# A change to a kernel

A Trainium2 kernel in raw Bass. Each change is traced through the code before it is run; then its result is given, and at the end why.

## The inputs

From the reference program:

~~~python
D_MODEL = 1024
BATCH = 1
SEQ = 256
DEPTH = 2
N_META = 16
D_MIX = D_MODEL
POOL_WIDTH = D_MIX // 4
POOL_WINDOWS = (2, 4, 8, 16)
POOL_GROUP = POOL_WIDTH // len(POOL_WINDOWS)
CONV_WIDTH = D_MIX // 4
CONV_K = 3
GLA_WIDTH = D_MIX // 2
GLA_HEADS = 4
GLA_DV = GLA_WIDTH // GLA_HEADS
GLA_DK = GLA_DV // 2
GLA_KW = GLA_HEADS * GLA_DK
GLA_GATE_RANK = 16
GLA_TAU = 16.0
GLA_CHUNK = 64
D_FF = 2816
FFN_RESID = 0.5
EPS = 1e-6
PROJ_SIZES = (POOL_WIDTH, CONV_WIDTH, CONV_WIDTH, CONV_WIDTH, GLA_KW, GLA_KW, GLA_WIDTH, GLA_GATE_RANK, GLA_WIDTH)
D_PROJ = sum(PROJ_SIZES)
kernel_name = 'hymba_pool_conv_gla_macaron_block'
_drawn_inputs = setup_inputs
def setup_inputs(seed: int = 0) -> dict:
    key = jax.random.key(seed)
    ks = jax.random.split(key, 22)
    f32 = jnp.float32
    nrm = lambda k, shape, s: jax.random.normal(k, shape, f32) * s
    gain = lambda k, shape: 1.0 + 0.02 * jax.random.normal(k, shape, f32)
    return {
        'x': nrm(ks[0], (BATCH, SEQ, D_MODEL), 1.0),
        'meta': nrm(ks[1], (N_META, D_MODEL), 1.0),
        'ffn1_pre': gain(ks[2], (DEPTH, D_MODEL)),
        'ffn1_post': gain(ks[3], (DEPTH, D_MODEL)),
        'ffn1_wg': nrm(ks[4], (DEPTH, D_MODEL, D_FF), D_MODEL ** -0.5),
        'ffn1_wu': nrm(ks[5], (DEPTH, D_MODEL, D_FF), D_MODEL ** -0.5),
        'ffn1_wd': nrm(ks[6], (DEPTH, D_FF, D_MODEL), D_FF ** -0.5),
        'mix_pre': gain(ks[7], (DEPTH, D_MODEL)),
        'mix_post': gain(ks[8], (DEPTH, D_MODEL)),
        'w_in': nrm(ks[9], (DEPTH, D_MODEL, D_PROJ), D_MODEL ** -0.5),
        'pool_w': nrm(ks[10], (DEPTH, len(POOL_WINDOWS), POOL_GROUP, POOL_GROUP), POOL_GROUP ** -0.5),
        'pool_scale': gain(ks[11], (DEPTH, POOL_WIDTH)),
        'conv_w': nrm(ks[12], (DEPTH, CONV_K, CONV_WIDTH), CONV_K ** -0.5),
        'gla_w2': nrm(ks[13], (DEPTH, GLA_GATE_RANK, GLA_KW), GLA_GATE_RANK ** -0.5),
        'gla_b2': nrm(ks[14], (DEPTH, GLA_KW), 0.01),
        'gla_norm': gain(ks[15], (DEPTH, GLA_WIDTH)),
        'w_out': nrm(ks[16], (DEPTH, D_MIX, D_MODEL), D_MIX ** -0.5),
        'ffn2_pre': gain(ks[17], (DEPTH, D_MODEL)),
        'ffn2_post': gain(ks[18], (DEPTH, D_MODEL)),
        'ffn2_wg': nrm(ks[19], (DEPTH, D_MODEL, D_FF), D_MODEL ** -0.5),
        'ffn2_wu': nrm(ks[20], (DEPTH, D_MODEL, D_FF), D_MODEL ** -0.5),
        'ffn2_wd': nrm(ks[21], (DEPTH, D_FF, D_MODEL), D_FF ** -0.5),
    }
def setup_inputs(seed=0):
    import zlib
    import numpy as np
    out = dict(_drawn_inputs(seed))
    spreads = {}
    factors = {'ffn1_post': 3.232,
     'mix_post': 2.691,
     'pool_scale': 12.181,
     'gla_b2': 8.0,
     'gla_norm': 13.593,
     'ffn2_pre': 4.072,
     'ffn2_post': 16.417}
    for name, (base, spread) in spreads.items():
        noise = np.random.default_rng([zlib.crc32(name.encode()), seed]).standard_normal(out[name].shape)
        drawn = base * np.exp(spread * noise) if base else spread * noise
        out[name] = __import__('jax').numpy.asarray(drawn.astype(out[name].dtype))
    for name, factor in factors.items():
        out[name] = (out[name] * factor).astype(out[name].dtype)
    return out
~~~

## The kernel

This version passes the check below. Parts that the changes do not touch are left out, as marked.

~~~python
from contextlib import ExitStack
import numpy as np
import concourse.bass as bass
from concourse import mybir
ALU = mybir.AluOpType
ACT = mybir.ActivationFunctionType
F32 = mybir.dt.float32
F32R = mybir.dt.float32r
I32 = mybir.dt.int32
U32 = mybir.dt.uint32
P = 128
NMETA = 16
D = 1024
KT = D // P
FF = 2816
FT = FF // P
GROUPS = FT // 2
HEADS = 4
EPS = 1e-6
RING = 4
UNIT = 2048
DOWN_K = (6, 6, 5, 5)
MAGIC = 1595932649.0
NEWTON = ((1.6819105, 0.70394764), (1.5000005, 0.50000016))
LOG_DECAY_MIN = -50.0
MIX_UNITS = 15
LATE = 4
WARM_START, WARM_BOUNDARY = 11, 6
C_QK = 1024
PROJ = (("glow", 2048, 128), ("v0", 1536, 256), ("pool", 0, 256), ("v1", 1792, 256), ("cb", 256, 256),
        ("cc", 512, 256), ("cu", 768, 256), ("g0", 2064, 256), ("g1", 2320, 256))
OUT = {name: n + 1 for n, name in enumerate(("glow", "qk", "v0", "pool", "v1", "cb", "cc", "cu", "g0", "g1"))}
EVACS = len(OUT)
JOB_BANK = (4, 4, 0, 0, 0, 4, 0, 4)
POOL_WINDOWS = (2, 4, 8, 16)
BASE = 4
LEVELS = (8, 16)
MASKED = 1 + len(LEVELS)
JOBS = MASKED + 5
# ... lines 40 to 53 left out
def trunk(nc, x, meta, ffn1_pre, ffn1_post, ffn1_wg, ffn1_wu, ffn1_wd, mix_pre, mix_post, w_in,
          pool_w, pool_scale, conv_w, gla_w2, gla_b2, gla_norm, w_out,
          ffn2_pre, ffn2_post, ffn2_wg, ffn2_wu, ffn2_wd, consts, out):
    SEQ = x.shape[1]
    T = SEQ + NMETA
    DEPTH = w_in.shape[0]
    TAIL = T - 2 * P
    FFN_UNITS = 2 * GROUPS + 4 * len(DOWN_K)
    phases = []
    u0 = 0
# ... lines 64 to 73 left out
    NB = len(phases)
    def weights(ph):
        wg, wu, wd = (ffn1_wg, ffn1_wu, ffn1_wd) if ph["kind"] == "ffn1" else (ffn2_wg, ffn2_wu, ffn2_wd)
        tiled = lambda w: w[ph["layer"]].rearrange("(k p) n -> p k n", p=P)
        return tiled(wg), tiled(wu), tiled(wd)
    ctx = ExitStack()
    with ctx:
        def sb(name, shape, dt=F32):
            return ctx.enter_context(nc.sbuf_tensor(name, shape, dt))
        def sem(name):
            return ctx.enter_context(nc.semaphore(name))
        h = sb("h", [P, KT, T])
        x_hi = sb("x_hi", [P, KT, T], F32R)
        x_lo = sb("x_lo", [P, KT, T], F32R)
        f = sb("f", [P, KT, T])
        raw = sb("raw", [P, RING, UNIT])
        w_hi = sb("w_hi", [P, RING, UNIT], F32R)
        w_lo = sb("w_lo", [P, RING, UNIT], F32R)
# ... lines 92 to 107 left out
        def mask(n, rows):
            at = P + 2 * T + n * P
            return cst[0:rows, at:at + rows].bitcast(U32)
        ffn_floats = 2 * FT * T + 8 * T
        PAD = 16
# ... lines 113 to 118 left out
        def place(name, shape, dt=F32):
            n = 4 * int(np.prod(shape[1:]))
            t = nc.alloc_sbuf_tensor_at(name, shape, dt, offset=arena_at + laid[0])
            laid[0] += n
            assert laid[0] <= arena_bytes, (name, laid[0], arena_bytes)
            return t
# ... lines 125 to 128 left out
        laid[0] = 0
        x_tok = place("x_tok", [P, 2, D])
        meta_tok = place("meta_tok", [NMETA, D])
        par_rows = place("par_rows", [P, P])
        out_tok = place("out_tok", [P, 2, D])
# ... lines 134 to 153 left out
        y_tmp = sq_new
        inv_dec = lt
        c_b = lt
        y_head = v
        f_flat = f[:, :, :].rearrange("p k t -> p (k t)")
        n_win = 2 * (PAD + T)
        pool_in, win_a, win_b = (f_flat[:, i * n_win:(i + 1) * n_win].rearrange("p (a t) -> p a t", a=2)
                                 for i in range(3))
        ps = ctx.enter_context(nc.psum_tensor("ps", [P, 8, 512], F32))
        raw_in = [sem(f"raw_in{i}") for i in range(RING)]
        unit_hi = sem("unit_hi")
        unit_lo = sem("unit_lo")
        unit_used = sem("unit_used")
        ident_in = sem("ident_in")
        gain_in = sem("gain_in")
        par_in = sem("par_in")
        masks_in = sem("masks_in")
        mix_in = sem("mix_in")
        x_in = sem("x_in")
        zeroed = sem("zeroed")
        ones_set = sem("ones_set")
        ends_tr = sem("ends_tr")
        staged = [sem(f"staged{i}") for i in range(4)]
        par_ready = sem("par_ready")
        h_ready = sem("h_ready")
        xh_ready = sem("xh_ready")
        xl_ready = sem("xl_ready")
        sq_ready = sem("sq_ready")
        pre_sum = sem("pre_sum")
        ss_pre = sem("ss_pre")
        pre_root = sem("pre_root")
        post_root = sem("post_root")
        eps_set = sem("eps_set")
        r_out = sem("r_out")
        late_scaled = sem("late_scaled")
        dve = sem("dve")
        gate_ready = sem("gate_ready")
# ... lines 191 to 228 left out
        C = {}
# ... lines 230 to 234 left out
        for name, _, per in rows:
# ... lines 236 to 238 left out
        def col(name, layer, i):
            base, per = C[name]
            c = base + layer * per + i
            return par[:, c:c + 1]
        def load_rows(eng, name, src, per, landed):
            r0 = C[name][0]
            if name == "conv_w":
                by_tile = src.rearrange("l j (a p) -> (l j a) p", p=P)
            else:
                by_tile = src.rearrange("l (a p) -> (l a) p", p=P)
            eng.dma_start(par_rows[r0:r0 + DEPTH * per, :], by_tile).then_inc(landed, 16)
        def f32(ap):
            return ap.bitcast(F32)
        def sum_bank(ph):
            return 5 if ph["kind"] == "mix" else 4
        def last_of(ph, what):
            return ph["u0"] + what + 1 + RING
        UP_UNITS = 2 * GROUPS
        MIX_SIZE = [UNIT] * 2 + [1024] + [UNIT] * 12
        @block.sync
        def _(sp):
            def load(slot, value, *copies):
                sp.wait_ge(unit_lo, value)
                for dst, src in copies:
                    sp.dma_start(dst, src).then_inc(raw_in[slot], 16)
            def first_loads():
                sp.dma_start(meta_tok[:, :], meta).then_inc(x_in, 16)
                for tt in range(2):
                    sp.dma_start(x_tok[:, tt], x[0, tt * P:(tt + 1) * P, :]).then_inc(x_in, 16)
                for name, src, per in rows[1:]:
                    load_rows(sp, name, src, per, par_in)
            def constant_loads():
                sp.dma_start(cst[:, P:], consts[:, P:]).then_inc(masks_in, 16)
                sp.dma_start(w2[:, :, :], gla_w2.rearrange("l r n -> r l n")).then_inc(mix_in, 16)
                sp.wait_ge(zeroed, 1)
                for g in range(2):
                    sp.dma_start(wp[g * 64:g * 64 + 64, :, :, g * 64:g * 64 + 64].rearrange("c l a d -> c (l a) d"),
                                 pool_w.rearrange("l (a g) c d -> g c (l a) d", g=2)[g]).then_inc(mix_in, 16)
            for ph in phases:
                u0, layer = ph["u0"], ph["layer"]
                if ph["kind"] != "mix":
                    wg, wu, wd = weights(ph)
                    def up_unit(j, value, cols):
                        slot = (u0 + j) % RING
                        dst = raw[:, slot].rearrange("p (s k n) -> p s k n", s=2, k=4)
                        ks = slice(4 * (j % 2), 4 * (j % 2) + 4)
                        load(slot, value, (dst[:, 0], wg[:, ks, cols]), (dst[:, 1], wu[:, ks, cols]))
                    for j in range(2):
                        up_unit(j, u0 + j + 1, slice(0, 256))
                        if j == 0 and u0 == 0:
                            first_loads()
                        if j == 1 and u0 == 0:
                            constant_loads()
                    with sp.Fori(0, GROUPS // 2) as i:
                        for j in range(4):
                            up_unit(2 + j, i * 4 + (u0 + 2 + j + 1), bass.ds(i * 512 + 256 + 256 * (j // 2), 256))
                    with sp.Fori(0, KT // 2) as i:
                        k0 = 0
                        for j, nk in enumerate(DOWN_K):
                            slot = (u0 + UP_UNITS + j) % RING
                            dst = raw[:, slot, 0:nk * 256].rearrange("p (k n) -> p k n", k=nk)
                            cols = bass.ds(i * 256, 256)
                            load(slot, i * 4 + (u0 + UP_UNITS + j + 1),
                                 (dst[:, 0:3], wd[:, k0:k0 + 3, cols]), (dst[:, 3:nk], wd[:, k0 + 3:k0 + nk, cols]))
                            k0 += nk
                else:
                    wi = w_in[layer].rearrange("(k p) n -> p k n", p=P)
                    wo = w_out[layer].rearrange("(k p) n -> p k n", p=P)
                    def block_unit(j, w, k0, nk, c0, n):
                        slot = (u0 + j) % RING
                        dst = raw[:, slot, 0:nk * n].rearrange("p (k n) -> p k n", k=nk)
                        half = nk // 2
                        load(slot, u0 + j + 1, (dst[:, 0:half], w[:, k0:k0 + half, c0:c0 + n]),
                             (dst[:, half:nk], w[:, k0 + half:k0 + nk, c0:c0 + n]))
                    block_unit(0, wi, 0, 4, C_QK, 512)
                    block_unit(1, wi, 4, 4, C_QK, 512)
                    for j, (_, c0, n) in enumerate(PROJ):
                        block_unit(2 + j, wi, 0, 8, c0, n)
                    for j in range(4):
                        block_unit(11 + j, wo, 4 * (j % 2), 4, 512 * (j // 2), 512)
            for n, (half, tt) in enumerate(((0, 0), (0, 1), (1, 0), (1, 1))):
                cols = slice(half * 512, half * 512 + 512)
                sp.wait_ge(staged[n], 1)
                sp.dma_start(out[0, tt * P:(tt + 1) * P, cols], out_tok[:, tt, cols]).then_inc(done_out, 16)
            sp.wait_ge(done_out, 64)
        @block.scalar
        def _(act):
            dummies = iter(range(tables.shape[1]))
            def load_table(function):
                n = next(dummies)
                act.activation(tables[:, n:n + 1], ones[:, 0:1], function)
            act.dma_start(cst[:, 0:P], consts[:, 0:P]).then_inc(ident_in, 16)
            load_rows(act, *rows[0], gain_in)
            act.wait_ge(ones_set, 1)
            load_table(ACT.Copy)
            def high(slot, n, arrived, free):
                act.wait_ge(raw_in[slot], arrived)
                act.wait_ge(unit_used, free)
                act.activation(w_hi[:, slot, 0:n], raw[:, slot, 0:n], ACT.Copy).then_inc(unit_hi, 1)
            def high_unit(u, n):
                high(u % RING, n, 32 * (u // RING + 1), u + 1)
            def split_h(bnd, gain, layer, t0):
                for kk in range(KT):
                    act.wait_ge(h_ready, 8 * bnd + kk + 1)
                    act.activation(x_hi[:, kk, t0:T], h[:, kk, t0:T], ACT.Copy,
                                   scale=col(gain, layer, kk)).then_inc(xh_ready, 1)
                    act.activation(f[:, kk, t0:T], h[:, kk, t0:T], ACT.Square).then_inc(sq_ready, 1)
            def pair_evac(blk, pair, bank, t0, sem_, count):
                src = ps[:, bank:bank + 2, 0:T - t0]
                if pair < 3:
                    act.wait_ge(sem_, count)
                    if pair == 2:
                        act.wait_ge(sq_sum, 3 * blk + 1)
                    dst = sq_acc if pair == 0 else sq_new
                    act.activation(dst[:, :, t0:T], src, ACT.Square).then_inc(sq_pair, 1)
                else:
                    act.wait_ge(sq_sum, 3 * blk + 2)
                    act.wait_ge(tile_done, blk + 1)
                    act.activation(sq_new[:, 0, t0:T], src[:, 0], ACT.Square).then_inc(sq_pair, 1)
                    act.wait_ge(sem_, count)
                    act.activation(sq_new[:, 1, t0:T], src[:, 1], ACT.Square).then_inc(sq_pair, 1)
                act.activation(f[:, 2 * pair:2 * pair + 2, t0:T], src, ACT.Copy).then_inc(pair_out, 1)
            def high_x(kk):
                act.wait_ge(h_ready, kk + 1)
                act.activation(x_hi[:, kk, :], h[:, kk, :], ACT.Copy, scale=col("ffn1_pre", 0, kk)).then_inc(xh_ready, 1)
            high_unit(0, UNIT)
            act.wait_ge(par_ready, 1)
            for kk in range(KT):
                high_x(kk)
            high_unit(1, UNIT)
            for kk in range(KT):
                act.activation(f[:, kk, :], h[:, kk, :], ACT.Square).then_inc(sq_ready, 1)
            act.wait_ge(eps_set, 1)
            load_table(ACT.Sqrt)
            for ph in phases:
                u0, layer, bnd, t0 = ph["u0"], ph["layer"], ph["b"], ph["t_in"]
                if bnd:
                    split_h(bnd, {"ffn1": "ffn1_pre", "mix": "mix_pre", "ffn2": "ffn2_pre"}[ph["kind"]], layer, t0)
                for u in range(3 if bnd else 2, RING):
                    high_unit(u0 + u, UNIT)
                def pre_rms():
                    act.wait_ge(ss_pre, bnd + 1)
                    act.activation(ms[:, t0:T], ps[:, sum_bank(ph), 0:T - t0], ACT.Sqrt, bias=eps[:, :],
                                   scale=1.0 / D).then_inc(pre_root, 1)
                if ph["kind"] != "mix":
                    fi = ph["f"]
                    def group(parity, ua, i4, i32, idx, dst, first=False):
                        if first and bnd == 0:
                            pre_rms()
                        high(ua % RING, UNIT, i32 + 32 * (ua // RING + 1), i4 + (ua + 1))
                        if first and bnd:
                            pre_rms()
                        if first:
                            load_table(ACT.Silu)
                        act.wait_ge(gate_ready, idx)
                        act.activation(gate[:, parity, :, t0:T], gate[:, parity, :, t0:T], ACT.Silu)\
                           .then_inc(silu_done, 1)
                        high((ua + 1) % RING, UNIT, i32 + 32 * ((ua + 1) // RING + 1), i4 + (ua + 2))
                        act.wait_ge(hid_mul, idx)
                        act.activation(dst, up[:, parity, :, t0:T], ACT.Copy).then_inc(hid_hi_ready, 1)
                    group(0, u0 + RING, 0, 0, GROUPS * fi + 1, hid_hi[:, 0:2, t0:T], first=True)
                    with act.Fori(0, GROUPS // 2) as i:
# ... lines 401 to 404 left out
                    for pair in range(KT // 2):
# ... lines 406 to 408 left out
                        for j in range(4):
                            u = d0 + 4 * pair + j + RING
                            if not last_pair:
                                high_unit(u, DOWN_K[j] * 256)
                            elif j < 3 and bnd < NB - 1:
                                high_unit(u, UNIT)
                        pair_evac(bnd, pair, 4 + 2 * (pair % 2), t0, unit_used, last_of(ph, UP_UNITS + 4 * pair + 3))
                else:
                    m, t1 = ph["m"], ph["t_out"]
                    def ahead(j):
                        high_unit(u0 + j + RING, MIX_SIZE[j + RING] if j + RING < MIX_UNITS else UNIT)
                    def decays(j):
                        act.wait_ge(dec_arg, JOBS * m + j + 1)
                        n = T if j < MASKED or j == JOBS - 1 else 2 * P
                        if j == 0:
                            act.activation(inv_dec[:, :, :], dec[:, 0], ACT.Exp, scale=-1.0).then_inc(inv_exp, 1)
                            act.wait_ge(inv_exp, m + 1)
                        act.activation(dec[:, j % 2, :, 0:n], dec[:, j % 2, :, 0:n], ACT.Exp).then_inc(dec_exp, 1)
# ... lines 427 to 463 left out
                    act.activation(v_tok[:, 0:2, :], ps[:, 4:6, :], ACT.Copy)
                    act.activation(v_tok[0:TAIL, 2, :], ps[0:TAIL, 6, :], ACT.Copy).then_inc(act_out, 1)
                    decays(2)
                    ahead(6)
# ... lines 468 to 486 left out
                    load_table(ACT.Silu)
                    act.wait_ge(unit_used, last_of(ph, 10))
                    def high_y(n, kk, src):
                        act.wait_ge(y_ready, 8 * m + n)
                        act.activation(x_hi[:, kk, :], src, ACT.Copy).then_inc(y_hi, 1)
                    for kk in range(4):
                        high_y(4, kk, (y_tmp if kk < 2 else c_cu)[:, kk % 2, :])
# ... lines 494 to 515 left out
        def _(v_):
            own = [0]
            def mark(ins):
                ins.then_inc(dve, 1)
                own[0] += 1
                return own[0]
            def low(slot, n, count):
                v_.wait_ge(unit_hi, count)
                v_.tensor_tensor(w_lo[:, slot, 0:n], raw[:, slot, 0:n], f32(w_hi[:, slot, 0:n]), ALU.subtract)\
                  .then_inc(unit_lo, 1)
            def low_unit(u, n):
                low(u % RING, n, u + 1)
            def rsqrt(src, n, mean, tmp, dst):
                c = mark(v_.tensor_scalar(mean, src, 1.0 / n, EPS, ALU.mult, ALU.add))
                v_.wait_ge(dve, c)
                c = mark(v_.tensor_scalar(dst.bitcast(I32), mean.bitcast(I32), -0.5, MAGIC, ALU.mult, ALU.add))
                for plus, minus in NEWTON:
                    v_.wait_ge(dve, c)
                    c = mark(v_.tensor_tensor(tmp, dst, dst, ALU.mult))
                    v_.wait_ge(dve, c)
                    c = mark(v_.scalar_tensor_tensor(tmp, tmp, -minus, mean, ALU.mult, ALU.mult))
                    v_.wait_ge(dve, c)
                    c = mark(v_.scalar_tensor_tensor(dst, tmp, plus, dst, ALU.add, ALU.mult))
                v_.wait_ge(dve, c)
            def tok(r, a, t0):
                return r[:, t0:T].unsqueeze(1).to_broadcast([P, a, T - t0])
            def new_h(bnd, post, pre, layer, layer_pre, t0, final):
                def low_x(kk):
                    v_.wait_ge(xh_ready, 8 * bnd + kk + 1)
                    v_.scalar_tensor_tensor(x_lo[:, kk, t0:T], h[:, kk, t0:T], col(pre, layer_pre, kk),
                                            f32(x_hi[:, kk, t0:T]), ALU.mult, ALU.subtract).then_inc(xl_ready, 1)
                c = {}
                def scale(kk, n):
                    v_.wait_ge(pair_out, 4 * (bnd - 1) + kk // 2 + 1)
                    c[kk] = c[kk + n - 1] = mark(v_.tensor_tensor(
                        f[:, kk:kk + n, t0:T], f[:, kk:kk + n, t0:T], tok(r_post, n, t0), ALU.mult))
                def add(kk):
                    if final and kk >= LATE:
                        v_.wait_ge(late_scaled, (kk - LATE) // 2 + 1)
                    else:
                        v_.wait_ge(dve, c[kk])
                    v_.scalar_tensor_tensor(h[:, kk, t0:T], f[:, kk, t0:T], col(post, layer, kk),
                                            h[:, kk, t0:T], ALU.mult, ALU.add).then_inc(h_ready, 1)
                for kk in range(KT):
                    if kk < 2:
                        scale(kk, 1)
                    elif kk % 2 == 0 and not (final and kk >= LATE):
                        scale(kk, 2)
                    if kk > 1 and not final:
                        low_x(kk - 2)
                    add(kk)
                if not final:
                    low_x(KT - 2)
                    low_x(KT - 1)
            def other_parameters():
                v_.wait_ge(ends_tr, 1 + KT + 1)
                c = mark(v_.tensor_copy(par[:, n_first:n_rows], ps[:, 6, T + n_first:T + n_rows]))
                v_.wait_ge(dve, c)
                for name in ("ffn1_post", "ffn2_post"):
                    cs = slice(C[name][0], C[name][0] + DEPTH * KT)
                    last = v_.tensor_scalar(par[:, cs], par[:, cs], 0.5, None, ALU.mult)
                c = mark(last)
                v_.wait_ge(dve, c)
                v_.sem_inc(par_ready, 1)
            v_.memset(ones[:, :], 1.0).then_inc(ones_set, 1)
            v_.memset(eps[:, :], EPS).then_inc(eps_set, 1)
            for _ in range(RING):
                v_.sem_inc(unit_lo, 1)
            v_.sem_inc(up_evac, 1)
            v_.sem_inc(up_evac, 1)
            low_unit(0, UNIT)
            v_.wait_ge(ends_tr, 1)
            v_.tensor_copy(par[:, 0:n_first], ps[:, 7, T:T + n_first]).then_inc(par_ready, 1)
            def low_x(kk):
                v_.wait_ge(xh_ready, kk + 1)
                v_.scalar_tensor_tensor(x_lo[:, kk, :], h[:, kk, :], col("ffn1_pre", 0, kk),
                                        f32(x_hi[:, kk, :]), ALU.mult, ALU.subtract).then_inc(xl_ready, 1)
            for kk in range(KT):
                v_.wait_ge(ends_tr, kk + 2)
                v_.tensor_copy(h[:, kk, :], ps[:, kk, 0:T]).then_inc(h_ready, 1)
            for kk in range(KT - 1):
                low_x(kk)
            low_unit(1, UNIT)
            low_x(KT - 1)
            POST = {"ffn1": "ffn1_post", "mix": "mix_post", "ffn2": "ffn2_post"}
            PRE = {"ffn1": "ffn1_pre", "mix": "mix_pre", "ffn2": "ffn2_pre"}
            for ph in phases:
                u0, layer, bnd, t0 = ph["u0"], ph["layer"], ph["b"], ph["t_in"]
                low_unit(u0 + (3 if bnd else 2), UNIT)
                def pre_rms():
                    v_.wait_ge(pre_root, bnd + 1)
                    c = mark(v_.reciprocal(r_pre[:, t0:T], ms[:, t0:T]))
                    v_.wait_ge(dve, c)
                def sum_squares(pair, ts):
                    v_.wait_ge(sq_pair, 5 * bnd + pair + 1)
                    v_.tensor_tensor(sq_acc[:, :, ts:T], sq_acc[:, :, ts:T], sq_new[:, :, ts:T], ALU.add)\
                      .then_inc(sq_sum, 1)
                    if pair == 2:
                        v_.wait_ge(sq_sum, 3 * bnd + 2)
                        v_.tensor_tensor(sq_acc[:, 0, ts:T], sq_acc[:, 0, ts:T], sq_acc[:, 1, ts:T], ALU.add)\
                          .then_inc(sq_sum, 1)
                if ph["kind"] != "mix":
                    fi = ph["f"]
                    def group(parity, ua, i4, idx, first=False):
                        if first and bnd == 0:
                            other_parameters()
                            pre_rms()
                            low_unit(3, UNIT)
                        low(ua % RING, UNIT, i4 + (ua + 1))
                        if first and bnd:
                            pre_rms()
                        v_.wait_ge(unit_used, i4 + (ua + 2))
                        v_.wait_ge(hid_lo_ready, idx)
                        bank = 4 * parity
                        v_.tensor_tensor(gate[:, parity, :, t0:T], ps[:, bank:bank + 2, 0:T - t0],
                                         tok(r_pre, 2, t0), ALU.mult).then_inc(gate_ready, 1)
                        v_.tensor_tensor(up[:, parity, :, t0:T], ps[:, bank + 2:bank + 4, 0:T - t0],
                                         tok(r_pre, 2, t0), ALU.mult).then_inc(up_evac, 1)
                        low((ua + 1) % RING, UNIT, i4 + (ua + 2))
                    group(0, u0 + RING, 0, GROUPS * fi + 1, first=True)
                    with v_.Fori(0, GROUPS // 2) as i:
# ... lines 637 to 639 left out
                    for pair in range(KT // 2):
                        last_pair = pair == KT // 2 - 1
                        for j in range(4):
                            u = d0 + 4 * pair + j + RING
                            if not last_pair:
                                low_unit(u, DOWN_K[j] * 256)
                            elif j < 3 and bnd < NB - 1:
                                low_unit(u, UNIT)
                        if pair in (1, 2):
                            sum_squares(pair, t0)
                    t_end = t0
                else:
                    m, t_end = ph["m"], ph["t_out"]
                    def ahead(j):
                        low_unit(u0 + j + RING, MIX_SIZE[j + RING] if j + RING < MIX_UNITS else UNIT)
                    def by_block(x_, bs, n):
                        return x_[:, :, 0:n].rearrange("p a (n s) -> p a n s", s=bs)
                    def exponents(j):
# ... lines 658 to 676 left out
                        else:
# ... lines 678 to 680 left out
                            v_.tensor_tensor(d[:, :, 2 * P:T], b[:, :, 2 * P:T], ref.to_broadcast([P, 2, TAIL]),
                                             ALU.subtract).then_inc(dec_arg, 1)
                    def keys_of(j):
                        if j == 0:
                            return lambda x_: x_[:, :, :]
                        if j == JOBS - 1:
                            return (lambda x_: x_[:, :, 0:2 * P])
                        bs = 2 * BASE << (j - 1)
                        n, hf = (T if T % bs == 0 else 2 * P), bs // 2
                        return (lambda x_: by_block(x_, bs, n)[:, :, :, 0:hf])
                    def k_decay(j):
                        v_.wait_ge(dec_exp, JOBS * m + j + 1)
                        if j >= 2:
                            v_.wait_ge(job_mm, JOBS * m + j - 1)
                        keys = keys_of(j)
                        d = dec[:, j % 2] if j else inv_dec
                        v_.tensor_tensor(keys(kd[:, j % 2]), keys(k), keys(d), ALU.mult).then_inc(k_dec, 1)
# ... lines 698 to 710 left out
                    def low_y(n, kk, src):
                        v_.wait_ge(y_hi, 8 * m + n)
                        v_.tensor_tensor(x_lo[:, kk, :], src, f32(x_hi[:, kk, :]), ALU.subtract).then_inc(y_lo, 1)
                    def out_of_psum(name, dst, bank, n_tiles=2, used=None):
                        if used is not None:
                            v_.wait_ge(unit_used, last_of(ph, used))
                        ins = v_.tensor_tensor(dst, ps[:, bank:bank + n_tiles, 0:T], tok(r_pre, n_tiles, 0), ALU.mult)
                        ins.then_inc(m_evac, 1)
                    ahead(0)
                    ahead(1)
                    pre_rms()
                    v_.wait_ge(unit_used, last_of(ph, 2))
                    v_.tensor_tensor(glow, ps[0:NMETA, 4, 0:T], r_pre[0:NMETA, :], ALU.mult).then_inc(m_evac, 1)
                    v_.wait_ge(m_cleared, m + 1)
# ... lines 725 to 841 left out
        def _(pool):
# ... lines 843 to 846 left out
            for ph in phases:
                bnd, t0 = ph["b"], ph["t_in"]
                one = pre_acc[:, 0:1]
                for n, (dst, a0, a1, tiles) in enumerate((
                        (pre_acc, f[:, 0:2], f[:, 2:4], 4), (pre_acc, pre_acc, f[:, 4:6], 6),
                        (one, one, pre_acc[:, 1:2], 6), (one, one, f[:, 6:7], 7), (one, one, f[:, 7:8], 8))):
                    pool.wait_ge(sq_ready, 8 * bnd + tiles)
                    if n:
                        pool.wait_ge(pre_sum, 5 * bnd + n)
                    pool.tensor_tensor(dst[:, :, t0:T], a0[:, :, t0:T], a1[:, :, t0:T], ALU.add).then_inc(pre_sum, 1)
                if ph["kind"] != "mix":
                    fi = ph["f"]
                    def group(parity, idx, dst_hi, dst_lo):
                        pool.wait_ge(silu_done, idx)
                        pool.wait_ge(up_evac, idx + 2)
                        pool.tensor_tensor(up[:, parity, :, t0:T], gate[:, parity, :, t0:T],
                                           up[:, parity, :, t0:T], ALU.mult).then_inc(hid_mul, 1)
                        pool.wait_ge(hid_hi_ready, idx)
                        pool.tensor_tensor(dst_lo, up[:, parity, :, t0:T], f32(dst_hi), ALU.subtract)\
                            .then_inc(hid_lo_ready, 1)
# ... lines 867 to 904 left out
                    def own(ins):
                        ins.then_inc(pool_own, 1)
                        step[0] += 1
                        pool.wait_ge(pool_own, step[0])
# ... lines 909 to 931 left out
        def _(pe):
            def mm3(out_, wh, wl, xh, xl, first, last):
                pe.matmul(out_, wh, xh, start=first, stop=False)
                pe.matmul(out_, wh, xl, start=False, stop=False)
                return pe.matmul(out_, wl, xh, start=False, stop=last)
            def unit(slot, count, view, k_list, m_list, bank, xs, t0, k_first, k_last, high=None, low=None,
                     m_sets=None, after=None, before_last=None, at=-1):
                pe.wait_ge(unit_lo, count)
                xh, xl = xs
                m_sets = m_sets or [m_list]
                def low_part(kk, kg, ms_):
                    pe.wait_ge(*low(kg))
                    for mm in ms_:
                        last = pe.matmul(ps[:, bank + mm, 0:T - t0], view(w_hi, kk, mm), xl[:, kg, t0:T],
                                         start=False, stop=kg == k_last)
                    return last
                for n, ms_ in enumerate(m_sets):
                    for kk, kg in enumerate(k_list):
                        if before_last and n == len(m_sets) - 1 and kk == at % len(k_list):
                            before_last()
                        outs = [ps[:, bank + mm, 0:T - t0] for mm in ms_]
                        if high:
                            pe.wait_ge(*high(kg))
                        for o, mm in zip(outs, ms_):
                            if not high:
                                last = mm3(o, view(w_hi, kk, mm), view(w_lo, kk, mm), xh[:, kg, t0:T], xl[:, kg, t0:T],
                                           kg == k_first, kg == k_last)
                            else:
                                pe.matmul(o, view(w_hi, kk, mm), xh[:, kg, t0:T], start=kg == k_first, stop=False)
                                pe.matmul(o, view(w_lo, kk, mm), xh[:, kg, t0:T], start=False, stop=False)
                        if high and kk:
                            low_part(kk - 1, kg - 1, ms_)
                    if high:
                        last = low_part(kk, kg, ms_)
                    if after and n < len(m_sets) - 1 and after[n] is not None:
                        last.then_inc(after[n], 1)
                last.then_inc(unit_used, 1)
            def up_view(slot):
                def view(w, kk, mm):
                    tiles = w[:, slot].rearrange("p (s k n) -> p s k n", s=2, k=4)
                    return tiles[:, mm // 2, kk, (mm % 2) * P:(mm % 2 + 1) * P]
                return view
            def k_view(slot, nk, n):
                def view(w, kk, mm):
                    return w[:, slot, 0:nk * n].rearrange("p (k n) -> p k n", k=nk)[:, kk, mm * P:(mm + 1) * P]
                return view
            def sum_h(ph, t0):
                pe.wait_ge(pre_sum, 5 * ph["b"] + 5)
                pe.matmul(ps[:, sum_bank(ph), 0:T - t0], ones[:, 0:P], pre_acc[:, 0, t0:T], start=True, stop=True)\
                  .then_inc(ss_pre, 1)
            def sum_f(blk, t0, part):
                if part == 0:
                    pe.wait_ge(sq_sum, 3 * blk + 3)
                else:
                    pe.wait_ge(sq_pair, 5 * blk + 3 + part)
                src = sq_new[:, part - 1, t0:T] if part else sq_acc[:, 0, t0:T]
                ins = pe.matmul(ps[:, 3, 0:T - t0], ones[:, 0:P], src, start=part == 0, stop=part == 2)
                if part == 2:
                    ins.then_inc(ss_post, 1)
            def stay_warm(bank, products):
                for _ in range(products):
                    pe.matmul(ps[:, bank, 0:T], ones[:, 0:P], ones[:, :], start=True, stop=True)
            for _ in range(RING):
                pe.sem_inc(unit_used, 1)
            pe.wait_ge(ones_set, 1)
            stay_warm(0, WARM_START)
            pe.wait_ge(ident_in, 16)
            pe.wait_ge(gain_in, 16)
            pe.transpose(ps[:, 7, T:T + n_first], par_rows[0:n_first, :], ident[0:n_first, 0:n_first])\
              .then_inc(ends_tr, 1)
            pe.wait_ge(x_in, 48)
            for kk in range(KT):
                if kk == KT - 1:
                    pe.wait_ge(par_ready, 1)
                pe.transpose(ps[:, kk, 0:NMETA], meta_tok[:, kk * P:(kk + 1) * P], ident[0:NMETA, 0:NMETA])
                for tt in range(2):
                    last = pe.transpose(ps[:, kk, NMETA + tt * P:NMETA + (tt + 1) * P],
                                        x_tok[:, tt, kk * P:(kk + 1) * P], ident)
                last.then_inc(ends_tr, 1)
            pe.wait_ge(h_ready, 4)
            for ph in phases:
                u0, layer, bnd, t0 = ph["u0"], ph["layer"], ph["b"], ph["t_in"]
                xs = (x_hi, x_lo)
                x_waits = dict(high=lambda kg: (xh_ready, 8 * bnd + kg + 1), low=lambda kg: (xl_ready, 8 * bnd + kg + 1))
                if ph["kind"] != "mix":
                    fi = ph["f"]
                    def group(parity, ja, i4, idx, before_last=None, **waits):
                        pe.wait_ge(up_evac, idx)
                        for j in range(2):
                            u = u0 + ja + j
                            unit(u % RING, i4 + (u + 1 + RING), up_view(u % RING), range(4 * j, 4 * j + 4), range(4),
                                 4 * parity, xs, t0, 0, KT - 1, before_last=before_last if j else None, **waits)
                    def before_last():
                        if bnd == 0:
                            pe.wait_ge(par_in, 16 * (len(rows) - 1))
                            pe.wait_ge(h_ready, KT)
                            pe.transpose(ps[:, 6, T:T + n_rows], par_rows[0:n_rows, :], ident[0:n_rows, 0:n_rows])\
                              .then_inc(ends_tr, 1)
                        sum_h(ph, t0)
                    group(0, 0, 0, GROUPS * fi + 1, before_last=before_last, **x_waits)
                    pe.wait_ge(pre_root, bnd + 1)
                    if bnd == 0:
                        pe.wait_ge(par_ready, 2)
                    with pe.Fori(0, GROUPS // 2) as i:
                        for g in (1, 2):
                            group(g % 2, 2 * g, i * 4, i * 2 + (GROUPS * fi + g + 1))
                    d0 = u0 + UP_UNITS
                    hid = (hid_hi, hid_lo)
                    pe.wait_ge(up_evac, GROUPS * fi + GROUPS + 1)
                    def hid_tile(kg):
                        return (hid_lo_ready, GROUPS * fi + kg // 2 + 1 + 2)
                    for pair in range(KT // 2):
# ... lines 1044 to 1046 left out
                        for j, nk in enumerate(DOWN_K):
                            u = d0 + 4 * pair + j
                            kw = {}
                            if pair == 0:
                                kw = dict(high=hid_tile, low=hid_tile)
                            if pair == 3 and j == 3:
                                sum_f(bnd, t0, 0)
                                kw = dict(m_sets=[[0], [1]], after=[tile_done], before_last=lambda: sum_f(bnd, t0, 1))
                            unit(u % RING, u + 1 + RING, k_view(u % RING, nk, 256), range(k0, k0 + nk), range(2),
                                 4 + 2 * (pair % 2), hid, t0, 0, FT - 1, **kw)
                            k0 += nk
                    sum_f(bnd, t0, 2)
                else:
                    m, t1 = ph["m"], ph["t_out"]
                    def proj(name, bank, **kw):
                        j = 2 + [n_ for n_, _, _ in PROJ].index(name)
                        n = PROJ[j - 2][2]
                        u = u0 + j
                        unit(u % RING, u + 1 + RING, k_view(u % RING, 8, n), range(8), range(n // P), bank, xs,
                             0, 0, KT - 1, **kw)
                    def wait_out(name):
                        pe.wait_ge(m_evac, EVACS * m + OUT[name])
# ... lines 1069 to 1084 left out
                    def v_token_major():
                        wait_out("v1")
                        for hh in range(HEADS):
                            for ch in range(2):
                                pe.transpose(ps[:, 4 + ch, hh * P:(hh + 1) * P], v[:, hh, ch * P:(ch + 1) * P], ident)
                            last = pe.matmul(ps[0:TAIL, 6, hh * P:(hh + 1) * P], v[:, hh, 2 * P:T], ident,
                                             start=True, stop=True)
                        last.then_inc(vt_mm, 1)
# ... lines 1093 to 1097 left out
                        def score(out_, a, s, t):
                            return pe.matmul(out_, kd[:, j % 2, a, s], qd[:, j % 2, a, :, t], start=True, stop=True)
# ... lines 1100 to 1120 left out
                    def taken(n):
                        pe.wait_ge(cp_out, MASKED * m + n)
                    def act_has(n):
                        pe.wait_ge(act_out, 6 * m + n)
# ... lines 1125 to 1162 left out
                    def out_unit(j, bank, **kw):
                        u = u0 + j
                        kh = 4 * ((j - 11) % 2)
                        unit(u % RING, u + 1 + RING, k_view(u % RING, 4, 512), range(kh, kh + 4), range(4),
                             bank, xs, t1, 0, KT - 1, **kw)
# ... lines 1168 to 1176 left out
                    wait_out("g1")
                    y_waits = dict(high=lambda kg: (y_hi, 8 * m + kg + 1), low=lambda kg: (y_lo, 8 * m + kg + 1))
                    out_unit(11, 0, **y_waits)
                    out_unit(12, 0, **y_waits)
# ... lines 1181 to 1186 left out
            for half in range(2):
                for tt in range(2):
                    for kk in range(4 * half, 4 * half + 4):
                        pe.wait_ge(h_ready, 8 * NB + kk + 1)
                        last = pe.transpose(ps[:, 2 * tt + half, (kk % 4) * P:(kk % 4 + 1) * P],
                                            h[:, kk, NMETA + tt * P:NMETA + (tt + 1) * P], ident)
                    last.then_inc(ends_tr, 1)
_INS = ["x", "meta", "ffn1_pre", "ffn1_post", "ffn1_wg", "ffn1_wu", "ffn1_wd", "mix_pre", "mix_post", "w_in",
        "pool_w", "pool_scale", "conv_w", "gla_w2", "gla_b2", "gla_norm", "w_out",
        "ffn2_pre", "ffn2_post", "ffn2_wg", "ffn2_wu", "ffn2_wd"]
def kernel(**inputs):
    import concourse.bacc as bacc
    from concourse.bass_utils import run_bass_kernel_spmd
    nc = bacc.Bacc("TRN2", target_bir_lowering=False, num_devices=1)
    arrays = {f"in_{n}": np.ascontiguousarray(inputs[n]) for n in _INS}
    arrays["in_consts"] = shape_constants(inputs["x"].shape[1] + NMETA)
    args = [nc.dram_tensor(n, a.shape, mybir.dt.from_np(a.dtype), kind="ExternalInput").ap()
            for n, a in arrays.items()]
    out = nc.dram_tensor("out", inputs["x"].shape, F32, kind="ExternalOutput").ap()
    trunk(nc, *args, out)
    r = run_bass_kernel_spmd(nc, [arrays], core_ids=[0])
    return r.results[0]["out"]
~~~

## The check

Each version is built for the chip and then run in the instruction-level simulator with its race detector on. The run must end, and the outputs must be finite and agree with the reference within bounds. A version can fail by a data race, a semaphore race, a deadlock, NaN or inf, wrong values, a read of memory that it has not written, or a refusal by the build. The simulator fills memory that was never written with NaN and refuses most reads of bytes that still belong to an earlier tile.

## Change 1, to the kernel above

~~~diff
--- before.py
+++ after.py
@@ -169,7 +169,10 @@
         par_in = sem("par_in")
         masks_in = sem("masks_in")
         mix_in = sem("mix_in")
-        x_in = sem("x_in")
+        x_in = [sem(f"x_in{i}") for i in range(2)]
+        first_in = sem("first_in")
+        first_hi = sem("first_hi")
+        first_lo = sem("first_lo")
         zeroed = sem("zeroed")
         ones_set = sem("ones_set")
         ends_tr = sem("ends_tr")
@@ -261,13 +264,19 @@
                 sp.wait_ge(unit_lo, value)
                 for dst, src in copies:
                     sp.dma_start(dst, src).then_inc(raw_in[slot], 16)
-            def first_loads():
-                sp.dma_start(meta_tok[:, :], meta).then_inc(x_in, 16)
-                for tt in range(2):
-                    sp.dma_start(x_tok[:, tt], x[0, tt * P:(tt + 1) * P, :]).then_inc(x_in, 16)
+            def first_unit():
+                wg, wu, _ = weights(phases[0])
+                dst = raw[:, 0].rearrange("p (s k n) -> p s k n", s=2, k=4)
+                sp.dma_start(meta_tok[:, :], meta).then_inc(x_in[0], 16)
+                for half in range(2):
+                    cols, ks = slice(half * 512, half * 512 + 512), slice(2 * half, 2 * half + 2)
+                    landed = raw_in[0] if half else first_in
+                    sp.dma_start(x_tok[:, 0, cols], x[0, 0:P, cols]).then_inc(x_in[half], 16)
+                    sp.dma_start(dst[:, 0, ks], wg[:, ks, 0:256]).then_inc(landed, 16)
+                    sp.dma_start(dst[:, 1, ks], wu[:, ks, 0:256]).then_inc(landed, 16)
+            def constant_loads():
                 for name, src, per in rows[1:]:
                     load_rows(sp, name, src, per, par_in)
-            def constant_loads():
                 sp.dma_start(cst[:, P:], consts[:, P:]).then_inc(masks_in, 16)
                 sp.dma_start(w2[:, :, :], gla_w2.rearrange("l r n -> r l n")).then_inc(mix_in, 16)
                 sp.wait_ge(zeroed, 1)
@@ -284,9 +293,10 @@
                         ks = slice(4 * (j % 2), 4 * (j % 2) + 4)
                         load(slot, value, (dst[:, 0], wg[:, ks, cols]), (dst[:, 1], wu[:, ks, cols]))
                     for j in range(2):
-                        up_unit(j, u0 + j + 1, slice(0, 256))
                         if j == 0 and u0 == 0:
-                            first_loads()
+                            first_unit()
+                        else:
+                            up_unit(j, u0 + j + 1, slice(0, 256))
                         if j == 1 and u0 == 0:
                             constant_loads()
                     with sp.Fori(0, GROUPS // 2) as i:
@@ -329,6 +339,9 @@
                 act.activation(tables[:, n:n + 1], ones[:, 0:1], function)
             act.dma_start(cst[:, 0:P], consts[:, 0:P]).then_inc(ident_in, 16)
             load_rows(act, *rows[0], gain_in)
+            for half in range(2):
+                cols = slice(half * 512, half * 512 + 512)
+                act.dma_start(x_tok[:, 1, cols], x[0, P:2 * P, cols]).then_inc(x_in[half], 16)
             act.wait_ge(ones_set, 1)
             load_table(ACT.Copy)
             def high(slot, n, arrived, free):
@@ -361,9 +374,22 @@
             def high_x(kk):
                 act.wait_ge(h_ready, kk + 1)
                 act.activation(x_hi[:, kk, :], h[:, kk, :], ACT.Copy, scale=col("ffn1_pre", 0, kk)).then_inc(xh_ready, 1)
-            high_unit(0, UNIT)
+            def first_high(half):
+                tiles = lambda w: w[:, 0].rearrange("p (s k n) -> p s k n", s=2, k=4)[:, :, 2 * half:2 * half + 2]
+                if half:
+                    act.wait_ge(raw_in[0], 32)
+                else:
+                    act.wait_ge(first_in, 32)
+                act.activation(tiles(w_hi), tiles(raw), ACT.Copy).then_inc(first_hi, 1)
             act.wait_ge(par_ready, 1)
-            for kk in range(KT):
+            for kk in range(2):
+                high_x(kk)
+            first_high(0)
+            for kk in range(2, 4):
+                high_x(kk)
+            first_high(1)
+            act.sem_inc(unit_hi, 1)
+            for kk in range(4, KT):
                 high_x(kk)
             high_unit(1, UNIT)
             for kk in range(KT):
@@ -583,19 +609,31 @@
                 v_.sem_inc(unit_lo, 1)
             v_.sem_inc(up_evac, 1)
             v_.sem_inc(up_evac, 1)
-            low_unit(0, UNIT)
+            def first_low(half):
+                tiles = lambda w: w[:, 0].rearrange("p (s n) -> p s n", s=2)[:, :, 512 * half:512 * half + 512]
+                v_.wait_ge(first_hi, half + 1)
+                v_.tensor_tensor(tiles(w_lo), tiles(raw), f32(tiles(w_hi)), ALU.subtract).then_inc(first_lo, 1)
             v_.wait_ge(ends_tr, 1)
             v_.tensor_copy(par[:, 0:n_first], ps[:, 7, T:T + n_first]).then_inc(par_ready, 1)
             def low_x(kk):
                 v_.wait_ge(xh_ready, kk + 1)
                 v_.scalar_tensor_tensor(x_lo[:, kk, :], h[:, kk, :], col("ffn1_pre", 0, kk),
                                         f32(x_hi[:, kk, :]), ALU.mult, ALU.subtract).then_inc(xl_ready, 1)
-            for kk in range(KT):
+            def copy_h(kk):
                 v_.wait_ge(ends_tr, kk + 2)
                 v_.tensor_copy(h[:, kk, :], ps[:, kk, 0:T]).then_inc(h_ready, 1)
-            for kk in range(KT - 1):
-                low_x(kk)
+            for kk in range(4):
+                copy_h(kk)
+            first_low(0)
+            low_x(0)
+            low_x(1)
+            first_low(1)
+            v_.sem_inc(unit_lo, 1)
+            for kk in range(4, KT):
+                copy_h(kk)
+                low_x(kk - 2)
             low_unit(1, UNIT)
+            low_x(KT - 2)
             low_x(KT - 1)
             POST = {"ffn1": "ffn1_post", "mix": "mix_post", "ffn2": "ffn2_post"}
             PRE = {"ffn1": "ffn1_pre", "mix": "mix_pre", "ffn2": "ffn2_pre"}
@@ -999,8 +1037,7 @@
             pe.wait_ge(gain_in, 16)
             pe.transpose(ps[:, 7, T:T + n_first], par_rows[0:n_first, :], ident[0:n_first, 0:n_first])\
               .then_inc(ends_tr, 1)
-            pe.wait_ge(x_in, 48)
-            for kk in range(KT):
+            def transpose_x(kk):
                 if kk == KT - 1:
                     pe.wait_ge(par_ready, 1)
                 pe.transpose(ps[:, kk, 0:NMETA], meta_tok[:, kk * P:(kk + 1) * P], ident[0:NMETA, 0:NMETA])
@@ -1008,7 +1045,29 @@
                     last = pe.transpose(ps[:, kk, NMETA + tt * P:NMETA + (tt + 1) * P],
                                         x_tok[:, tt, kk * P:(kk + 1) * P], ident)
                 last.then_inc(ends_tr, 1)
-            pe.wait_ge(h_ready, 4)
+            pe.wait_ge(x_in[0], 48)
+            for kk in range(4):
+                transpose_x(kk)
+            def first_unit():
+                view = up_view(0)
+                pe.wait_ge(h_ready, 4)
+                for half in range(2):
+                    pe.wait_ge(first_lo, half + 1)
+                    for kk in range(2 * half, 2 * half + 2):
+                        pe.wait_ge(xh_ready, kk + 1)
+                        for mm in range(4):
+                            pe.matmul(ps[:, mm, 0:T], view(w_hi, kk, mm), x_hi[:, kk, :], start=kk == 0, stop=False)
+                            pe.matmul(ps[:, mm, 0:T], view(w_lo, kk, mm), x_hi[:, kk, :], start=False, stop=False)
+                    if half == 0:
+                        pe.wait_ge(x_in[1], 32)
+                        for kk in range(4, KT):
+                            transpose_x(kk)
+                    for kk in range(2 * half, 2 * half + 2):
+                        pe.wait_ge(xl_ready, kk + 1)
+                        for mm in range(4):
+                            last = pe.matmul(ps[:, mm, 0:T], view(w_hi, kk, mm), x_lo[:, kk, :], start=False,
+                                             stop=False)
+                last.then_inc(unit_used, 1)
             for ph in phases:
                 u0, layer, bnd, t0 = ph["u0"], ph["layer"], ph["b"], ph["t_in"]
                 xs = (x_hi, x_lo)
@@ -1019,6 +1078,9 @@
                         pe.wait_ge(up_evac, idx)
                         for j in range(2):
                             u = u0 + ja + j
+                            if u == 0 and not j and waits:
+                                first_unit()
+                                continue
                             unit(u % RING, i4 + (u + 1 + RING), up_view(u % RING), range(4 * j, 4 * j + 4), range(4),
                                  4 * parity, xs, t0, 0, KT - 1, before_last=before_last if j else None, **waits)
                     def before_last():
~~~

### Trace

1. Hunks in order.
- Semaphores: `x_in` becomes two; `first_in`, `first_hi` and `first_lo` are new.
- Sync: `first_unit()` replaces `up_unit(0)` and `first_loads()`. It fills `meta_tok`, `x_tok[:, 0]` and `raw` slot 0 by halves. The `par_in` loads move into `constant_loads()`.
- Sync loop: unit 0 no longer goes through `load`, so it loses its wait on `unit_lo`.
- Scalar: two DMAs into `x_tok[:, 1]`.
- Scalar: `first_high(half)` writes `w_hi` slot 0 in halves, interleaved with `high_x`, and `act.sem_inc(unit_hi, 1)` follows.
- Vector: `first_low(half)` writes `w_lo` slot 0, `copy_h` and `low_x` are interleaved, and `v_.sem_inc(unit_lo, 1)` is added.
- Tensor: `transpose_x(kk)` is split 4 + 4. `first_unit()` uses banks 0 to 3, with transposes into banks 4 to 7 in its middle.
- Tensor: `group` calls `first_unit()` when `u == 0 and not j and waits`.

2. Does each transpose wait cover its data? `x_in[0]` receives 16 from `meta_tok`, 16 from `x_tok[:, 0, 0:512]` and 16 from the scalar queue's `x_tok[:, 1, 0:512]`, which is 48. `pe.wait_ge(x_in[0], 48)` is the full sum, and kk 0 to 3 read columns 0 to 511. `x_in[1]` receives 16 + 16 = 32, waited in full before kk 4 to 7 read columns 512 to 1023. Each wait needs the complete total, so it closes although two queues contribute.

3. Do the halves of unit 0 land before they are read? `first_in` gets 2 x 16 for k 0:2 of both weights. `raw_in[0]` gets 2 x 16 for k 2:4. The waits are `first_in` 32 and `raw_in[0]` 32. Unit 4 later asks `raw_in[0]` for 32 * (4 // 4 + 1) = 64, which is 32 + 32, so the counts agree. The dropped `unit_lo >= 1` wait was met by the initial increments alone, and `raw` slot 0 has no earlier user in the printed lines.

4. Do the views match? `first_high` takes `[:, :, 2*half:2*half+2]` of `(s k n)` with n = 256, which is floats 512*half to 512*half+511 in each 1024-float s part. `first_low` takes `512 * half:512 * half + 512` of `(s n)`. These are the same bytes. `up_view(0)` reads k tile kk, so half 0 uses tiles 0 and 1 and half 1 uses tiles 2 and 3. Operands are SBUF to SBUF, with a partition dimension first and equal dimensions on both sides, so nothing here is illegal.

5. Is there a cycle? By hand:
- Tensor: `ends_tr` goes 1 (parameters), then 2 to 5 for kk 0 to 3. It then waits for `h_ready` 4.
- Vector: `par` copy, `copy_h` 0 to 3 (`h_ready` 4), then `first_hi >= 1`.
- Scalar: `par_ready` 1, `high_x(0)`, `high_x(1)`, `first_high(0)`, `high_x(2)`, `high_x(3)`, `first_high(1)`. None needs tensor work beyond kk 3.
- Vector: `first_low(0)`, `low_x(0)`, `low_x(1)`, `first_low(1)`, then `copy_h(4)` waits for `ends_tr` 6.
- Tensor: `first_lo` 1 and `xh_ready` 1, 2 arrive, it issues the high products, then transposes 4 to 7, taking `ends_tr` to 9. It waits for `xl_ready` 1, 2, already reachable.
- Half 1 needs `xl_ready` 3, 4, from `low_x(2)` after `copy_h(4)` and `low_x(3)` after `copy_h(5)`. Both depend only on transposes already issued.
- Last trip: `copy_h(7)`, `low_x(5)`, `low_unit(1)` waits for `unit_hi` 2, then `low_x(6)` and `low_x(7)`. Scalar reaches `high_x(7)` on `h_ready` 8, then `high_unit(1)`, with `raw_in[1]` 32 and `unit_used` 2 (4 initially). No cycle.

6. Do the interleaved transposes hurt the open accumulation in banks 0 to 3? They write banks 4 to 7. The Trainium skill's PSUM page limits the cleared region to the written bank and its quadrants, so the partial sums keep their bits. `start=kk == 0` occurs once per bank. Unit 1 has k 4 to 7 and stops at 7. Before the first product `pe.wait_ge(h_ready, 4)` orders the vector reads of banks 0 to 3. Bank 7 is covered by `par_ready` 1. `sum_h` into bank 4 and the bank 6 transpose follow `pe.wait_ge(h_ready, KT)`. This is clean.

7. Does the special branch trigger only once? Phase 0 has u0 = 0, ja = 0, j = 0, with nonempty `x_waits`. In the loop ja is 2 or 4 and `waits` is empty; later u0 is positive. `unit_used` goes from 4 to 5 on the last product, and scalar's `high` for unit 4 asks for 5 before overwriting `w_hi` slot 0. Good.

8. What does the bare `unit_hi` increment release? Unit 0's value 1. The next wait is `low_unit(1)` for 2, supplied by the engine-attached increment of `high_unit(1)`. `first_low` waits on attached `first_hi` increments instead. The early increment on this side does no damage.

9. What does the bare `unit_lo` increment release? The lines are `v_.tensor_tensor(tiles(w_lo), tiles(raw), ...).then_inc(first_lo, 1)` in `first_low(1)`, then `v_.sem_inc(unit_lo, 1)`. Before, the subtraction itself carried `unit_lo`. After the four initial increments this makes 5. On sync, the loop's first trip loads units 2, 3, 4, 5 for values 3, 4, 5, 6. Unit 4 has slot 4 % 4 = 0 and executes `sp.wait_ge(unit_lo, 5)`, then DMAs into `raw[:, 0]`, whose k 2:4 parts are what `first_low(1)` reads.

10. Is that increment ordered behind completion of `first_low(1)`? No `v_.wait_ge(first_lo, 2)` stands between. The Trainium skill's PSUM page says semaphore operations are sequencer-only, and that the sequencer waits only for earlier instructions to be dispatched, so such a standalone increment, with no wait or drain before it, is no completion signal. The same file's `other_parameters` does `v_.wait_ge(dve, c)` before `v_.sem_inc(par_ready, 1)`. Here 5 can appear while the subtraction still reads `raw` slot 0.

11. Could another wait cover the DMA? The scalar read of the slot is covered, since `v_.wait_ge(first_hi, 2)` precedes the increment. The vector read is not: sync's path to unit 4 has only `unit_lo` 2, 3, 4, 5 and `zeroed`. `unit_lo` 6, attached to `low_unit(1)`, would cover it but is asked for only by unit 5. The DMA's write of slot 0 and the vector read stay unordered.

12. Does the tensor engine suffer as well? It waits on `first_lo` 1 and 2, attached to the subtractions, so `w_lo` slot 0 is ready. Unit 1 waits for `unit_lo` 6, which comes from `low_unit(1)`. No second fault.

13. Weighing: data placement, accumulation, counts and wait cycles close. The one open place is `v_.sem_inc(unit_lo, 1)` directly behind `first_low(1)`, which lets sync refill `raw` slot 0 without ordering after its last reader. Values may well come out right in time, since DMA latency is long, but a race detector should report the pair. The forecast is a data race on `raw` slot 0; the remaining doubt is whether the detector treats a standalone increment as following the engine's earlier work.

Verdict before the run: it fails with a data race (chance of passing: 27 in 100).

### Result

The version failed with a data race.

~~~text
RaceCondition: Single-core race (core 0)
WRITE(raw) without proper synchronization with prior op READ(raw) which is DVE instruction #8, but this WRITE is only synchronized with DVE instructions through #7. The current op is SDMA packets on HWDGE queue of SP (qSPDynamicHW) engines 0,1,2,3,4,5,6,7,8,9,10,11,12,13,14,15 (#26 on engine 0).
Prior Instruction I-1691 : DVE TensorTensor wait:S[first_hi]>=1 out=[dt.float32r@w_lo_set:[[8192, 128], [1024, 2], [1, 512]]] in=[dt.float32@raw_set:[[8192, 128], [1024, 2], [1, 512]], dt.float32@w_hi_set:[[8192, 128], [1024, 2], [1, 512]]] op=AluOpType.subtract  update:S[first_lo]++1
Current Instruction I-136 :  SP DMACopy out=[dt.float32@raw_set:[[8192, 128], [256, 4], [1, 256]], R64[SP_bcreg0_lo:SP_bcreg0_hi]] in=[dt.float32@in_ffn1_wg_set:R[SP_tmp_134][[2816, 128], [360448, 4], [1, 256]], R64[SP_bcreg0_lo:SP_bcreg0_hi]] queue=qSPDynamicHW mode=Copy oob_is_err=True cce_op=AluOpType.bypass single_packet=False ant_dge_precooked=True  update:S[raw_in0]+=16
~~~

## Trying a fix

Steps 9 to 11 found this. DVE #8, `wait:S[first_hi]>=1`, is `first_low(0)`; the SP write is ordered only through #7, `copy_h(3)`. Both halves precede the bare `v_.sem_inc(unit_lo, 1)`. The repair must wait for `first_lo` 2 before it.

~~~diff
--- before.py
+++ after.py
@@ -629,4 +629,5 @@
             low_x(1)
             first_low(1)
+            v_.wait_ge(first_lo, 2)
             v_.sem_inc(unit_lo, 1)
             for kk in range(4, KT):
~~~

`first_lo` reaches 2 only when both subtractions have completed, so `unit_lo` 5 now orders the refill of `raw` slot 0 behind both vector reads; `first_hi` 2 already covers the scalar reads. No count changes, and the new wait needs nothing from tensor or sync beyond what `first_low(1)` needed, so no cycle forms. The remaining risk is a second fault that the race hid, perhaps in left-out lines; the printed counts close. Chance of passing: 92 in 100.

The patched version passed the check.

The run confirms that, with the wait, sync's refill of `raw` slot 0 follows both vector reads, and that the race hid no second fault that the check finds; the patched version was not run on a chip. The patch cures the fault and keeps the halves. The vector queue now holds `copy_h(4)` until `first_low(1)` completes. Carrying `unit_lo` on the second subtraction, with the tensor engine's wait for `first_lo` 2 changed to `unit_lo` 5, would be another way.

## Why change 1 failed

The deciding rule is in the Trainium skill's PSUM page: a sequencer-only increment waits for the dispatch of earlier instructions, not for their completion. Before change 1, `low_unit(0)` carried the `unit_lo` increment on the subtraction itself, so the value that released unit 4's DMA was a completion signal. The hazard is real on a chip, though DMA latency may hide it; that was not run.

The trace in hindsight. Steps 9 to 11 decided it, and they hold. The trace stopped short on the pair: it followed only `first_low(1)` and its k 2:4 tiles, while the reported reader is `first_low(0)`, and the first copy of unit 4 writes all four k tiles of the `wg` part. The same increment leaves both reads open. The doubt in step 13, whether the checker takes a standalone increment as following earlier vector work, is settled for this case: it does not.

To carry over. When a change splits a unit's work and gives the pieces a new semaphore, check that the old semaphore, which frees the source buffer, is still raised by the completion of the last reader or after a wait on it or an explicit drain of its engine, or that the refill is ordered behind the readers by another wait, and check every piece that reads the buffer.
